# A change to a kernel

A Trainium2 kernel in raw Bass. Each change is traced through the code before it is run; then its result is given, and at the end why.

## The inputs

From the reference program:

~~~python
D_MODEL = 1024
BATCH = 1
SEQ = 1024
DEPTH = 1
LRU_WIDTH = D_MODEL
LRU_BLOCK_W = 256
LRU_BLOCKS = LRU_WIDTH // LRU_BLOCK_W
CONV_W = 4
LRU_C = 8.0
N_HEADS = 8
HEAD_DIM = D_MODEL // N_HEADS
ATTN_WIDTH = N_HEADS * HEAD_DIM
Q_BLOCK = 128
N_GROUPS = 4
EXPERTS_PER_GROUP = 8
N_EXPERTS = N_GROUPS * EXPERTS_PER_GROUP
TOP_K = 2
D_EXPERT = D_MODEL // 2
ROUTE_BLOCK = 128
EPS = 1e-6
IN_WIDTHS = (LRU_WIDTH, LRU_WIDTH, ATTN_WIDTH, ATTN_WIDTH, ATTN_WIDTH, N_HEADS, D_MODEL, D_MODEL)
IN_WIDTH = sum(IN_WIDTHS)
kernel_name = 'hybrid_rglru_fox_hmoe'
_drawn_inputs = setup_inputs
def setup_inputs(seed: int = 0) -> dict:
    key = jax.random.key(seed)
    ks = jax.random.split(key, 23)
    f32 = jnp.float32
    def nrm(k, shape, fan_in):
        return jax.random.normal(k, shape, f32) * (fan_in ** -0.5)
    u = jax.random.uniform(ks[9], (DEPTH, LRU_WIDTH), f32, minval=0.9, maxval=0.999)
    a0 = u ** (1.0 / LRU_C)
    return {
        'x': jax.random.normal(ks[0], (BATCH, SEQ, D_MODEL), f32),
        'g_mix': 1.0 + 0.05 * jax.random.normal(ks[1], (DEPTH, D_MODEL), f32),
        'w_in': nrm(ks[2], (DEPTH, D_MODEL, IN_WIDTH), D_MODEL),
        'conv_w': nrm(ks[3], (DEPTH, CONV_W, LRU_WIDTH), CONV_W),
        'conv_b': 0.02 * jax.random.normal(ks[4], (DEPTH, LRU_WIDTH), f32),
        'w_rg_a': nrm(ks[5], (DEPTH, LRU_BLOCKS, LRU_BLOCK_W, LRU_BLOCK_W), LRU_BLOCK_W),
        'b_rg_a': 0.02 * jax.random.normal(ks[6], (DEPTH, LRU_WIDTH), f32),
        'w_rg_x': nrm(ks[7], (DEPTH, LRU_BLOCKS, LRU_BLOCK_W, LRU_BLOCK_W), LRU_BLOCK_W),
        'b_rg_x': 0.02 * jax.random.normal(ks[8], (DEPTH, LRU_WIDTH), f32),
        'lru_lambda': jnp.log(a0) - jnp.log1p(-a0),
        'b_forget': 2.0 + 0.1 * jax.random.normal(ks[10], (DEPTH, N_HEADS), f32),
        'w_lru_out': nrm(ks[11], (DEPTH, LRU_WIDTH, D_MODEL), LRU_WIDTH),
        'w_attn_out': nrm(ks[12], (DEPTH, ATTN_WIDTH, D_MODEL), ATTN_WIDTH),
        'w_out': nrm(ks[13], (DEPTH, D_MODEL, D_MODEL), D_MODEL),
        'g_ffn': 1.0 + 0.05 * jax.random.normal(ks[14], (DEPTH, D_MODEL), f32),
        'w_route_group': nrm(ks[15], (DEPTH, D_MODEL, N_GROUPS), D_MODEL),
        'b_route_group': 0.01 * jax.random.normal(ks[16], (DEPTH, N_GROUPS), f32),
        'w_route_expert': nrm(ks[17], (DEPTH, D_MODEL, N_EXPERTS), D_MODEL),
        'b_route_expert': 0.01 * jax.random.normal(ks[18], (DEPTH, N_EXPERTS), f32),
        'w_exp_gate': nrm(ks[19], (DEPTH, N_EXPERTS, D_MODEL, D_EXPERT), D_MODEL),
        'w_exp_up': nrm(ks[20], (DEPTH, N_EXPERTS, D_MODEL, D_EXPERT), D_MODEL),
        'w_exp_down': nrm(ks[21], (DEPTH, N_EXPERTS, D_EXPERT, D_MODEL), D_EXPERT),
        'g_final': 1.0 + 0.05 * jax.random.normal(ks[22], (D_MODEL,), f32),
    }
def setup_inputs(seed=0):
    import zlib
    import numpy as np
    out = dict(_drawn_inputs(seed))
    spreads = {}
    factors = {'b_rg_a': 24.215,
     'b_rg_x': 7.984,
     'b_forget': 120.216,
     'b_route_group': 5.589,
     'b_route_expert': 3.73}
    for name, (base, spread) in spreads.items():
        noise = np.random.default_rng([zlib.crc32(name.encode()), seed]).standard_normal(out[name].shape)
        drawn = base * np.exp(spread * noise) if base else spread * noise
        out[name] = jnp.asarray(drawn.astype(out[name].dtype))
    for name, factor in factors.items():
        out[name] = (out[name] * factor).astype(out[name].dtype)
    return out
~~~

## The kernel

This version passes the check below. Parts that the changes do not touch are left out, as marked.

~~~python
import concourse.bass as bass
from concourse import mybir
F32 = mybir.dt.float32
F32R = mybir.dt.float32r
I32 = mybir.dt.int32
U32 = mybir.dt.uint32
ALU = mybir.AluOpType
ACT = mybir.ActivationFunctionType
AX = mybir.AxisListType
P = 128
D = 1024
T = 1024
# ... lines 13 to 23 left out
NE = NG * EG
# ... lines 25 to 28 left out
BLK = 96
MOST = -(-T // BLK)
MAXX = 2 * T // BLK + 2 * T // BLK % 2
RAW, SPLIT = 12, 3
SLOTS = (NE + MAXX) * BLK
# ... lines 34 to 36 left out
    def put(self, name, shape, dt=F32):
        size = 4
        for n in shape[1:]:
            size *= n
        place = self.nc.alloc_sbuf_tensor_at(name, shape, dt, offset=self.at)
        self.at += (size + 31) // 32 * 32
        assert self.at <= self.end, (name, self.at, self.end)
        return place
class Steps:
    def __init__(self, engine, sem, start=0):
        self.engine, self.sem, self.start, self.n = engine, sem, start, 0
# ... lines 48 to 51 left out
class Kernel:
    def __init__(self, nc, ins, out):
# ... lines 54 to 62 left out
        self.xn_d = dram("xn_d", (T, D))
        self.slots_d = dram("slots_d", (SLOTS + BLK, 1), I32)
        self.y_d = dram("y_d", (SLOTS, D))
        self.stage_sems = []
        low, high = (nc.SBUF_PARTITION_SIZE_BYTES - nc.sbuf_bytes_remaining + 31) // 32 * 32, nc.sbuf_usable_end
        fixed = Map(nc, low, high)
        self.ident = fixed.put("ident", [P, P])
# ... lines 70 to 75 left out
        self.dest = fixed.put("dest", [P, 2, NT], I32)
        self.blocks = fixed.put("blocks", [1, 32], I32)
        mixer = Map(nc, fixed.at, high)
# ... lines 79 to 81 left out
        self.w_l = [Map(nc, low + s * 4 * KD * WB, high).put(f"w_l{s}", [P, KD, WB], F32R) for s in range(2)]
        self.act_start, self.high, self.fixed_end = mixer.at, high, fixed.at
# ... lines 84 to 94 left out
        self.e_hi, self.e_lo, self.e_used = ([self.sem(f"e_{n}{s}") for s in range(SPLIT)] for n in ("hi", "lo", "used"))
# ... lines 96 to 100 left out
        self.ps = [nc.alloc_psum_tensor(f"ps{t}", [P, 2 * HALF], F32) for t in range(4)]
    def sem(self, name):
        self.stage_sems.append(self.nc.alloc_semaphore(name))
        return self.stage_sems[-1]
# ... lines 105 to 109 left out
    def work(self):
        return Map(self.nc, self.work_start, self.high)
    def load_block(self, eng, s, p, src):
        if type(p) is not int or p > 0:
# ... lines 114 to 123 left out
    def w_block(self, w, col):
        return w.rearrange("(k p) n -> p k n", p=P)[:, :, bass.ds(col, WB)]
    def product(self, pe, ps, s, c, chunks_in=None):
        wh, wl = (w[s][:, :, c * P:(c + 1) * P] for w in (self.w_h, self.w_l))
        for k in range(KD):
            if chunks_in is not None:
# ... lines 130 to 136 left out
    def product_rows(self, pe, ps, s, tile, chunks_in=None):
        rows = slice(tile * P, (tile + 1) * P)
        for k in range(KD):
            if chunks_in is not None:
# ... lines 141 to 145 left out
    def norm_in(self):
        nc, k_ = self.nc, self
# ... lines 148 to 159 left out
        turned, high, low = self.sem("na_turned"), self.sem("na_high"), self.sem("na_low")
# ... lines 161 to 167 left out
        with nc.Block() as block:
# ... lines 169 to 175 left out
            def _(act):
# ... lines 177 to 190 left out
                for h in range(2):
                    for k in range(KD):
                        act.wait_ge(turned, h * KD + k + 1)
                        act.activation(k_.uh[:, k, h * HALF:(h + 1) * HALF], k_.ps[k % 4][:, 0:HALF], ACT.Copy,
                                       scale=k_.gm[:, k:k + 1]).then_inc(high, 1)
            @block.gpsimd
            def _(pool):
# ... lines 198 to 201 left out
                pool.affine_select(out=k_.ident[:, :], in_=k_.ones[:, :], compare_op=ALU.is_equal, fill=0.0,
# ... lines 203 to 208 left out
            def _(pe):
                pe.wait_ge(consts, 5)
                pe.wait_ge(prm_loaded, 16 * len(vectors))
                pe.transpose(turn, rows[:, :], k_.ident[:, :]).then_inc(prm_mm, 1)
                for h in range(2):
                    pe.wait_ge(scaled, 4 * h + 4)
                    for k in range(KD):
# ... lines 216 to 218 left out
                        for t in range(4):
                            mm = pe.transpose(k_.ps[k % 4][:, t * P:(t + 1) * P],
                                              xt[:, 4 * h + t, k * P:(k + 1) * P], k_.ident[:, :])
                        mm.then_inc(turned, 1)
            @block.vector
            def _(dve):
# ... lines 225 to 247 left out
                for h in range(2):
                    for k in range(KD):
                        dve.wait_ge(high, h * KD + k + 1)
# ... lines 251 to 254 left out
    def lru_qk(self):
        nc, k_ = self.nc, self
# ... lines 257 to 275 left out
        sem = self.sem
        rg_loaded, rg_hi, rg_lo = (sem(f"rg_{n}") for n in ("loaded", "hi", "lo"))
# ... lines 278 to 289 left out
        with nc.Block() as block:
# ... lines 291 to 316 left out
            def _(pool):
# ... lines 318 to 320 left out
                with pool.Fori(0, MAXX) as j:
                    pool.dma_start(k_.y_d[bass.ds(NE * BLK + BLK * j, BLK), :].rearrange("p (a n) -> p a n", n=P),
                                   zeros[0:BLK, :].unsqueeze(1).to_broadcast([BLK, D // P, P])).then_inc(filled, 16)
# ... lines 324 to 400 left out
            def _(dve):
# ... lines 402 to 408 left out
                with dve.Fori(0, turns) as i:
                    steps = Steps(dve, own, i * PER)
                    dve.wait_ge(a_done, 2 * i)
                    steps.did(dve.tensor_scalar(cur[:, :, :], k_.prm[:, bass.ds(2 * i, 2), :], 1.0, None, ALU.mult))
# ... lines 413 to 436 left out
                    for m in range(2):
# ... lines 438 to 444 left out
                        dve.tensor_tensor(k_.mix[:, bass.ds(2 * i + m, 1), :].rearrange("p a t -> p (a t)"),
# ... lines 446 to 451 left out
        nc, k_ = self.nc, self
# ... lines 453 to 510 left out
    def merge_gates(self):
        nc, k_ = self.nc, self
# ... lines 513 to 524 left out
        f_loaded, f_hi, f_lo, f_mm, sized, d_exp, one, d_ln, own, ones_set, c_hi, c_lo = (
            self.sem(f"d_{n}") for n in ("loaded", "hi", "lo", "mm", "sized", "exp", "one", "ln", "own", "ones",
                                         "c_hi", "c_lo"))
# ... lines 528 to 531 left out
        with nc.Block() as block:
# ... lines 533 to 586 left out
            def _(act):
# ... lines 588 to 590 left out
                def turn(i, last):
                    for s, c in both:
                        act.wait_ge((k_.w_first, k_.w_used)[c][s], p0 + i + 1)
                        if type(i) is not int or i > 0:
# ... lines 595 to 646 left out
    def branch_out(self, branch):
        nc, k_ = self.nc, self
# ... lines 649 to 659 left out
        loaded, gated = named("loaded"), named("gated")
# ... lines 661 to 664 left out
        with nc.Block() as block:
# ... lines 666 to 715 left out
            def _(dve):
# ... lines 717 to 720 left out
                with dve.Fori(0, n_pairs) as i:
                    k_.split_lo(dve, 1, p0 + i)
                    for s, c in both:
                        dve.wait_ge((k_.w_first, k_.w_used)[c][s], p0 + i + 1)
                        dve.wait_ge(loaded[s][c], 16 * (i + 1))
                        mix = k_.mix[:, bass.ds(4 * i + 2 * s + c, 1), :].rearrange("p a t -> p (a t)")
# ... lines 727 to 751 left out
    def attention(self):
        nc, k_ = self.nc, self
# ... lines 754 to 762 left out
        sem = self.sem
# ... lines 764 to 773 left out
        def back(i, n, by):
            if n - by >= 0:
                return (i, n - by) if n - by < tiles else None
            return None if type(i) is int and i == 0 else (i - 1, n - by + tiles)
# ... lines 778 to 785 left out
        def later(engine, semaphore, count):
            if type(count) is not int or count > 0:
                engine.wait_ge(semaphore, count)
        with nc.Block() as block:
# ... lines 790 to 816 left out
            def _(pe):
# ... lines 818 to 833 left out
                def turn(i, n):
                    pe.wait_ge(scaled, tiles * i + n + 1)
                    for st in of_tile[n]:
                        _, kb, m = parts[st]
                        later(pe, lo, len(parts) * i + st - 1)
                        for j in range(m):
                            mm = pe.transpose(turned(st)[:, j * P:(j + 1) * P],
                                              sb[n % SB][:, (kb + j) * P:(kb + j + 1) * P], k_.ident[:, :])
# ... lines 842 to 865 left out
            def _(act):
                def high(i, n):
# ... lines 868 to 882 left out
                def step(i, n):
                    if tile := back(i, n, 2):
                        high(*tile)
# ... lines 886 to 925 left out
    def project(self):
        nc, k_ = self.nc, self
# ... lines 928 to 940 left out
        with nc.Block() as block:
# ... lines 942 to 970 left out
            def _(dve):
# ... lines 972 to 977 left out
                def turn(i, last):
                    for s in range(2):
                        for t in range(NT):
# ... lines 981 to 984 left out
                            part = k_.x2[:, t, bass.ds(WB * (2 * i + s), WB)]
# ... lines 986 to 992 left out
    def route(self):
        nc, k_, ins = self.nc, self, self.ins
        low = Map(nc, self.fixed_end, self.work_start)
        self.e_raw = [low.put(f"e_raw{r}", [P, 4, HALF]) for r in range(RAW)]
        self.e_l = [Map(nc, self.fixed_end + r * 16 * HALF, self.high).put(f"e_l{r}", [P, 4, HALF], F32R)
                    for r in range(RAW)]
        high = Map(nc, self.x2_end, self.high)
        self.e_h = [high.put(f"e_h{r}", [P, 4, HALF], F32R) for r in range(SPLIT)]
        self.split_end = high.at
        self.raw_end = low.at
        work = Map(nc, self.raw_end, self.work_start)
        put, sem = work.put, self.sem
        NL = NG + NE
        g_b, b_r, w_r = put("rt_g", [P, D]), put("rt_b", [P, NL]), put("rt_w", [P, KD, NL])
        xn = [high.put(f"rt_xn{b}", [P, D]) for b in range(2)]
        xt = high.put("rt_xt", [P, KD, 2 * P])
        by_expert = put("rt_by_expert", [NL, T])
        zeros = put("rt_zeros", [BLK, NE + MAXX + 1], I32)
# ... lines 1011 to 1017 left out
        tok = put("rt_tok", [P, NT], I32)
# ... lines 1019 to 1022 left out
        jj, before, which = put("rt_jj", [1, NX, NE]), put("rt_before", [1, NX, NE]), put("rt_which", [1, NX])
# ... lines 1024 to 1032 left out
        with nc.Block() as block:
            @block.sync
            def _(sp):
# ... lines 1036 to 1042 left out
                sp.dma_start(k_.slots_d.rearrange("(p n) a -> p (n a)", p=BLK), zeros[:, :]).then_inc(filled, 16)
# ... lines 1044 to 1046 left out
                with sp.Fori(0, tiles) as i:
                    for b in range(2):
                        sp.wait_ge(scaled, 2 * i + b + 1)
                        sp.dma_start(k_.xn_d[bass.ds((2 * i + b) * P, P), :], xn[b][:, :]).then_inc(stored[b], 16)
# ... lines 1051 to 1056 left out
            def _(pool):
# ... lines 1058 to 1064 left out
                iota(e_base[:, :, :], [[0, NT], [BLK, NE]], 0, 0)
                iota(limit[:, :, :], [[0, NE], [BLK, MOST - 1]], BLK, 0)
# ... lines 1067 to 1073 left out
                for s in range(2):
                    pool.wait_ge(dest_out, s + 1)
                    for t in range(NT):
                        pool.indirect_dma_start(
                            out=k_.slots_d, out_offset=bass.IndirectOffsetOnAxis(ap=k_.dest[:, s, t:t + 1], axis=0),
                            in_=tok[:, t:t + 1], in_offset=None).then_inc(scattered, 16)
                pool.wait_ge(scattered, 16 * 2 * NT)
            @block.tensor
            def _(pe):
                pe.wait_ge(in_sem, 16 * 5)
                with pe.Fori(0, tiles) as i:
                    for b in range(2):
                        pe.wait_ge(scaled, 2 * i + b + 1)
                        pe.wait_ge(copied, 2 * i)
                        for k in range(KD):
                            mm = pe.transpose(k_.ps[b][:, k * P:(k + 1) * P], xn[b][:, k * P:(k + 1) * P], k_.ident[:, :])
                        mm.then_inc(turned, 1)
                    pe.wait_ge(copied, 2 * i + 2)
                    for k in range(KD):
                        mm = pe.matmul(k_.ps[2][0:NL, bass.ds(2 * P * i, 2 * P)], w_r[:, k, :], xt[:, k, :],
# ... lines 1094 to 1096 left out
                for t in range(NT):
                    mm = pe.transpose(k_.ps[3][:, t * NL:(t + 1) * NL], by_expert[:, t * P:(t + 1) * P],
                                      k_.ident[0:NL, 0:NL])
# ... lines 1100 to 1109 left out
            def _(act):
# ... lines 1111 to 1122 left out
                for m in range(SPLIT):
                    k_.piece_hi(act, (0, 0, m))
            @block.vector
            def _(dve):
# ... lines 1127 to 1129 left out
                with dve.Fori(0, tiles) as i:
                    for b in range(2):
# ... lines 1132 to 1134 left out
                        dve.scalar_tensor_tensor(out=xn[b][:, :], in0=k_.x2[:, bass.ds(t, 1), :].rearrange("p a n -> p (a n)"),
                                                 scalar=rstd[:, bass.ds(t, 1)], in1=g_b[:, :], op0=ALU.mult,
# ... lines 1137 to 1179 left out
                dve.wait_ge(exped, 2)
                did(dve.tensor_scalar(inv[:, :], ex[:, :], 1.0, None, ALU.add))
                did(dve.reciprocal(inv[:, :], inv[:, :]))
                tt(k_.wgt[:, 0, :], inv[:, :], gsum[:, :], ALU.mult)
                tt(k_.wgt[:, 1, :], k_.wgt[:, 0, :], ex[:, :], ALU.mult)
                dve.wait_ge(rank_mm, 1)
                did(dve.tensor_copy(cnt[:, :], k_.ps[0][:, NT * NE:(NT + 1) * NE]))
                tt(over[:, :, :], cnt[:, :].unsqueeze(2).to_broadcast([P, NE, MOST - 1]), limit[:, :, :], ALU.is_gt)
                did(dve.tensor_reduce(extra[:, :], over[:, :, :], AX.X, ALU.add))
                did(dve.tensor_tensor_scan(ends[:, :], k_.ones[:, 0:NE], extra[:, :], 0.0, ALU.mult, ALU.add))
                tt(shift[:, :], ends[:, :], extra[:, :], ALU.subtract)
                did(dve.tensor_scalar(shift[:, :], shift[:, :], float(BLK), float(BLK * (NE - 1)), ALU.mult, ALU.add))
                tt(shift[:, :], shift[:, :], e_base[:, 0, :], ALU.subtract)
                rank = k_.ps[0][:, 0:NT * NE].rearrange("p (t e) -> p t e", e=NE)
                did(dve.tensor_scalar(eq[:, :, :], rank, float(BLK), None, ALU.is_ge))
                tt(eq[:, :, :], eq[:, :, :], shift[:, :].unsqueeze(1).to_broadcast([P, NT, NE]), ALU.mult)
                tt(e_base[:, :, :], e_base[:, :, :], rank, ALU.add)
                tt(e_base[:, :, :], e_base[:, :, :], eq[:, :, :], ALU.add)
                for s, oh in enumerate((oh1, oh2)):
                    tt(oh[:, :, :], oh[:, :, :], e_base[:, :, :], ALU.mult)
                    did(dve.tensor_reduce(dst[:, :], oh[:, :, :], AX.X, ALU.add))
                    dve.tensor_copy(k_.dest[:, s, :], dst[:, :]).then_inc(dest_out, 1)
                tt(before[:, :, :], ends[0:1, :].unsqueeze(1).to_broadcast([1, NX, NE]), jj[:, :, :], ALU.is_le)
                did(dve.tensor_reduce(which[:, :], before[:, :, :], AX.X, ALU.add))
                did(dve.tensor_scalar(which[:, :], which[:, :], float(NE - 1), None, ALU.min))
                did(dve.tensor_copy(k_.blocks[:, 0:NX], which[:, :]))
                did(dve.tensor_copy(k_.blocks[:, NX:NX + 1], ends[0:1, NE - 1:NE]))
                for m in range(SPLIT):
                    k_.piece_lo(dve, (0, 0, m))
    def raw_slot(self, piece):
        j, b, m = piece
        return (6 * b + m) % RAW, j // 2 + (6 * b + m) // RAW
    def loads_of(self, j):
        rest = ((6, "down", 0, j), (7, "down", 1, j), (8, "up", 0, j + 1), (9, "up", 1, j + 1),
                (10, "gate", 0, j + 2), (11, "gate", 1, j + 2))
        return rest if type(j) is not int or j < NE - 2 else rest[:4]
    def load_piece(self, eng, piece, kind, half, e, first=False):
        j, b, m = piece
        if not first:
            eng.wait_ge(self.e_used[m % SPLIT], 2 * j + m // SPLIT + 1 - RAW // SPLIT)
        w = self.ins["w_exp_" + kind][0][e].rearrange("(k p) n -> p k n", p=P)
        src = w[:, :, half * HALF:(half + 1) * HALF] if kind == "down" else w[:, 4 * half:4 * half + 4, :]
        slot, _ = self.raw_slot(piece)
        eng.dma_start(self.e_raw[slot][:, :, :], src).then_inc(self.e_in[slot], 16)
    def piece_hi(self, act, piece):
        j, b, m = piece
        slot, before = self.raw_slot(piece)
        act.wait_ge(self.e_in[slot], 16 * (before + 1))
        used = 2 * j + m // SPLIT
        if type(used) is not int or used > 0:
            act.wait_ge(self.e_used[m % SPLIT], used)
        act.activation(self.e_h[m % SPLIT][:, :, :], self.e_raw[slot][:, :, :], ACT.Copy).then_inc(self.e_hi[m % SPLIT], 1)
    def piece_lo(self, dve, piece):
        j, b, m = piece
        slot, _ = self.raw_slot(piece)
        dve.wait_ge(self.e_hi[m % SPLIT], 2 * j + m // SPLIT + 1)
        dve.tensor_tensor(self.e_l[slot][:, :, :], self.e_raw[slot][:, :, :],
                          self.e_h[m % SPLIT][:, :, :].bitcast(F32), ALU.subtract).then_inc(self.e_lo[m % SPLIT], 1)
    def piece_done(self, eng, piece):
        j, b, m = piece
        eng.wait_ge(self.e_used[m % SPLIT], 2 * j + m // SPLIT + 1)
    def piece_products(self, pe, ps, rows_h, rows_l, piece, first_piece, last_piece):
        j, b, m = piece
        slot, _ = self.raw_slot(piece)
        pe.wait_ge(self.e_lo[m % SPLIT], 2 * j + m // SPLIT + 1)
        w_h, w_l = self.e_h[m % SPLIT], self.e_l[slot]
        for k in range(4):
            for x, w, first, last in ((rows_h, w_h, k == 0, False), (rows_h, w_l, False, False),
                                      (rows_l, w_h, False, k == 3)):
                mm = pe.matmul(ps, x[:, k, :], w[:, k, :], start=first and first_piece, stop=last and last_piece)
        mm.then_inc(self.e_used[m % SPLIT], 1)
    def experts(self):
        nc, k_ = self.nc, self
        work, high = Map(nc, self.raw_end, self.work_start), Map(nc, self.split_end, self.high)
        xg = [high.put(f"e_xg{b}", [BLK, D]) for b in range(2)]
        xt_h = [work.put(f"e_xth{b}", [P, KD, BLK], F32R) for b in range(2)]
        xt_l = [work.put(f"e_xtl{b}", [P, KD, BLK], F32R) for b in range(2)]
        silu = work.put("e_silu", [BLK, FE])
        hid = work.put("e_hid", [BLK, FE])
        y_sb = [high.put(f"e_y{b}", [BLK, D]) for b in range(2)]
# ... lines 1260 to 1266 stand in the diff
        by_chunk = lambda ps: ps.rearrange("p (k t) -> p k t", t=P)[:, :, 0:BLK]
        ps_x, ps_h = by_chunk(k_.ps[0][:, :]), by_chunk(k_.ps[2][:, 0:HALF])
# ... lines 1269 to 1286 stand in the diff
            for k in range(KD):
                mm = pe.transpose(ps_x[:, k, :], xg[b][:, k * P:(k + 1) * P], ident)
            mm.then_inc(x_mm, 1)
        def gate(pe, j, b, half, piece):
            if half == 0:
                pe.wait_ge(x_lo, j + 1)
                pe.wait_ge(silu_out, j)
            ks = slice(4 * half, 4 * half + 4)
            k_.piece_products(pe, ps_g, xt_h[b][:, ks, :], xt_l[b][:, ks, :], piece, half == 0, half == 1)
        def up(pe, j, b, half, piece):
            if half == 0:
                pe.wait_ge(hid_out, j)
            ks = slice(4 * half, 4 * half + 4)
            k_.piece_products(pe, ps_u, xt_h[b][:, ks, :], xt_l[b][:, ks, :], piece, half == 0, half == 1)
        def turn_h(pe, j):
            pe.wait_ge(hid_out, j + 1)
            pe.wait_ge(h_lo, j)
            for k in range(4):
                mm = pe.transpose(ps_h[:, k, :], hid[:, k * P:(k + 1) * P], ident)
            mm.then_inc(h_mm, 1)
        def down(pe, j, half, piece):
            if half == 0:
                pe.wait_ge(h_lo, j + 1)
                pe.wait_ge(y_out, j)
            k_.piece_products(pe, ps_y[:, half * HALF:(half + 1) * HALF], ht_h, ht_l, piece, True, True)
        def x_high(act, j, b, used):
            act.wait_ge(x_mm, j + 1)
            if used is not None:
                k_.piece_done(act, used)
            act.activation(xt_h[b][:, :, :], ps_x, ACT.Copy).then_inc(x_hi, 1)
        def x_low(dve, j, b):
            dve.wait_ge(x_hi, j + 1)
            dve.tensor_tensor(xt_l[b][:, :, :], ps_x, xt_h[b][:, :, :].bitcast(F32), ALU.subtract).then_inc(x_lo, 1)
        def act_silu(act, j, gate_piece):
            k_.piece_done(act, gate_piece)
            act.wait_ge(hid_out, j)
            act.activation(silu[:, :], ps_g, ACT.Silu).then_inc(silu_out, 1)
        def hidden(dve, j, up_piece):
            dve.wait_ge(silu_out, j + 1)
            k_.piece_done(dve, up_piece)
            dve.wait_ge(h_mm, j)
            dve.tensor_tensor(hid[:, :], silu[:, :], ps_u, ALU.mult).then_inc(hid_out, 1)
        def h_high(act, j, last_down):
            act.wait_ge(h_mm, j + 1)
            if last_down is not None:
                k_.piece_done(act, last_down)
            act.activation(ht_h[:, :, :], ps_h, ACT.Copy).then_inc(h_hi, 1)
        def h_low(dve, j):
            dve.wait_ge(h_hi, j + 1)
            dve.tensor_tensor(ht_l[:, :, :], ps_h, ht_h[:, :, :].bitcast(F32), ALU.subtract).then_inc(h_lo, 1)
        def rows_out(act, j, b, down_piece):
            k_.piece_done(act, down_piece)
            act.wait_ge(y_stored[b], 16 * (j // 2))
            act.activation(y_sb[b][:, :], ps_y[:, :], ACT.Copy).then_inc(y_out, 1)
            act.wait_ge(y_out, j + 1)
            act.dma_start(k_.y_d[bass.ds(BLK * j, BLK), :], y_sb[b][:, :]).then_inc(y_stored[b], 16)
        def in_pairs(engine, body, from_pair, to_pair):
            with engine.Fori(from_pair, to_pair) as i:
                for b in range(2):
                    body(2 * i + b, b)
        def beyond(engine, body):
            n = engine.value_load(k_.blocks[0:1, n_over:n_over + 1], min_val=0, max_val=MAXX)
            with engine.If(0 < n):
                with engine.Fori(0, MAXX // 2) as i:
                    for b in range(2):
                        with engine.If(2 * i + b < n):
                            body(NE + 2 * i + b, b, 2 * i + b)
            return n
        listed = lambda engine, at, most: engine.value_load(k_.blocks[0:1, bass.ds(at, 1)], min_val=0, max_val=most)
        with nc.Block() as block:
            @block.sync
            def _(sp):
                def body(j, b):
                    for m, kind, half, e in k_.loads_of(j):
                        k_.load_piece(sp, (j, b, m), kind, half, e)
                body(1, 1)
                in_pairs(sp, body, 1, NE // 2 - 1)
                body(NE - 2, 0)
                for m in (4, 5):
                    k_.load_piece(sp, (NE - 1, 1, m), "down", m - 4, NE - 1)
                def other(j, b, t):
                    e = listed(sp, t, NE - 1)
                    for m in range(6):
                        k_.load_piece(sp, (j, b, m), ("gate", "up", "down")[m // 2], m % 2, e)
# ... lines 1371 to 1387 stand in the diff
                def body(j, b):
                    turn_x(pe, j + 1, 1 - b)
                    up(pe, j, b, 0, (j, b, 2))
                    up(pe, j, b, 1, (j, b, 3))
                    gate(pe, j + 1, 1 - b, 0, (j, b, 4))
                    turn_h(pe, j)
                    gate(pe, j + 1, 1 - b, 1, (j, b, 5))
                    for h in range(2):
                        down(pe, j, h, (j, b, 6 + h))
                in_pairs(pe, body, 0, NE // 2 - 1)
                body(NE - 2, 0)
                j, b = NE - 1, 1
                for h in range(2):
                    up(pe, j, 1, h, (j, b, 2 + h))
                turn_h(pe, j)
                for h in range(2):
                    down(pe, j, h, (j, b, 4 + h))
                def other(j, b, t):
                    turn_x(pe, j, b)
                    for h in range(2):
                        gate(pe, j, b, h, (j, b, h))
                    for h in range(2):
                        up(pe, j, b, h, (j, b, 2 + h))
                    turn_h(pe, j)
                    for h in range(2):
                        down(pe, j, h, (j, b, 4 + h))
                beyond(pe, other)
            @block.scalar
            def _(act):
                x_high(act, 0, 0, None)
                k_.piece_hi(act, (0, 0, SPLIT))
                def body(j, b, first=False):
                    act_silu(act, j, (j, b, -1) if not first else (0, 0, 1))
                    x_high(act, j + 1, 1 - b, (j, b, -3) if not first else None)
                    k_.piece_hi(act, (j, b, 4))
                    for m in (5, 6):
                        k_.piece_hi(act, (j, b, m))
                    h_high(act, j, (j, b, 1) if not first else None)
                    for m in (7, 8, 9):
                        k_.piece_hi(act, (j, b, m))
                    rows_out(act, j, b, (j, b, 7))
                body(0, 0, True)
                body(1, 1)
                in_pairs(act, body, 1, NE // 2 - 1)
                body(NE - 2, 0)
                j, b = NE - 1, 1
                act_silu(act, j, (j, b, -1))
                for m in (4, 5):
                    k_.piece_hi(act, (j, b, m))
                h_high(act, j, (j, b, 1))
                rows_out(act, j, 1, (j, b, 5))
                def other(j, b, t):
                    k_.piece_hi(act, (j, b, 0))
                    x_high(act, j, b, (j, b, -3))
                    for m in (1, 2, 3):
                        k_.piece_hi(act, (j, b, m))
                    act_silu(act, j, (j, b, 1))
                    for m in (4, 5):
                        k_.piece_hi(act, (j, b, m))
                    h_high(act, j, (j, b, -1))
                    rows_out(act, j, b, (j, b, 5))
# ... lines 1449 to 1454 stand in the diff
                    x_low(dve, j + 1, 1 - b)
                    k_.piece_lo(dve, (j, b, 4))
                    k_.piece_lo(dve, (j, b, 5))
                    hidden(dve, j, (j, b, 3))
                    k_.piece_lo(dve, (j, b, 6))
                    h_low(dve, j)
                    for m in (7, 8, 9):
                        k_.piece_lo(dve, (j, b, m))
                in_pairs(dve, body, 0, NE // 2 - 1)
                body(NE - 2, 0)
                j, b = NE - 1, 1
                k_.piece_lo(dve, (j, b, 4))
                hidden(dve, j, (j, b, 3))
                k_.piece_lo(dve, (j, b, 5))
                h_low(dve, j)
                def other(j, b, t):
                    k_.piece_lo(dve, (j, b, 0))
                    x_low(dve, j, b)
                    for m in (1, 2, 3, 4):
                        k_.piece_lo(dve, (j, b, m))
                    hidden(dve, j, (j, b, 3))
                    k_.piece_lo(dve, (j, b, 5))
                    h_low(dve, j)
                beyond(dve, other)
    def combine(self):
        nc, k_ = self.nc, self
        work = Map(nc, self.fixed_end, self.work_start)
        RING = 4
        yg = [[work.put(f"cb_y{r}{s}", [P, D]) for s in range(2)] for r in range(RING)]
        ob = [work.put(f"cb_o{b}", [P, D]) for b in range(2)]
        g_b, square = work.put("cb_g", [P, D]), work.put("cb_square", [P, D])
        total, mean, rstd, power = (work.put(f"cb_{n}", [P, NT]) for n in ("total", "mean", "rstd", "power"))
        sem = self.sem
        got = [[sem(f"cb_got{r}{s}") for s in range(2)] for r in range(RING)]
        g_in, const, first, added, squared, averaged, powered, normed = (
            sem("cb_" + n) for n in ("g", "const", "first", "added", "squared", "averaged", "powered", "normed"))
        stored = [sem(f"cb_stored{b}") for b in range(2)]
        with nc.Block() as block:
            @block.gpsimd
            def _(pool):
                pool.memset(power[:, :], -0.5).then_inc(const, 1)
                pool.wait_ge(const, 1)
                def root(t):
                    pool.wait_ge(averaged, t + 1)
                    pool.tensor_tensor(rstd[:, t:t + 1], mean[:, t:t + 1], power[:, t:t + 1], ALU.pow).then_inc(powered, 1)
                for t in range(NT):
                    if t >= RING:
                        pool.wait_ge(added, t - RING + 1)
                    for s in range(2):
                        pool.indirect_dma_start(
                            out=yg[t % RING][s][:, :], out_offset=None, in_=k_.y_d,
                            in_offset=bass.IndirectOffsetOnAxis(ap=k_.dest[:, s, t:t + 1], axis=0))\
                            .then_inc(got[t % RING][s], 16)
                    if t >= RING - 1:
                        root(t - RING + 1)
                for t in range(NT - RING + 1, NT):
                    root(t)
            @block.sync
            def _(sp):
                sp.dma_start(g_b[:, :], k_.ins["g_final"].partition_broadcast(P)).then_inc(g_in, 16)
                for t in range(NT):
                    sp.wait_ge(normed, t + 1)
                    sp.dma_start(k_.out[t * P:(t + 1) * P, :], ob[t % 2][:, :]).then_inc(stored[t % 2], 16)
                for b in range(2):
                    sp.wait_ge(stored[b], 16 * NT // 2)
            @block.scalar
            def _(act):
                for t in range(NT):
                    act.wait_ge(added, t + 1)
                    act.activation(square[:, :], k_.x2[:, t, :], ACT.Square, accum_out=total[:, t:t + 1]).then_inc(squared, 1)
                    act.wait_ge(squared, t + 1)
            @block.vector
            def _(dve):
                def averages(t):
                    dve.wait_ge(squared, t + 1)
                    dve.tensor_scalar(mean[:, t:t + 1], total[:, t:t + 1], 1.0 / D, EPS, ALU.mult, ALU.add)\
                        .then_inc(averaged, 1)
                def norm(t):
                    dve.wait_ge(powered, t + 1)
                    if t >= 2:
                        dve.wait_ge(stored[t % 2], 16 * (t // 2))
                    dve.scalar_tensor_tensor(out=ob[t % 2][:, :], in0=k_.x2[:, t, :], scalar=rstd[:, t:t + 1],
                                             in1=g_b[:, :], op0=ALU.mult, op1=ALU.mult).then_inc(normed, 1)
                dve.wait_ge(g_in, 16)
                for t in range(NT):
# ... lines 1540 to 1573 left out
~~~

## The check

Each version is built for the chip and then run in the instruction-level simulator with its race detector on. The run must end, and the outputs must be finite and agree with the reference within bounds. A version can fail by a data race, a semaphore race, a deadlock, NaN or inf, wrong values, a read of memory that it has not written, or a refusal by the build. The simulator fills memory that was never written with NaN and refuses most reads of bytes that still belong to an earlier tile. The race detector takes semaphore waits and drains, with what follows from them, as order. Queue order serves between TensorE's matmuls and transposes, except in the row-tile case below; on another engine it does not order a compute instruction's write after an earlier compute instruction's read, whatever the distance. It also counts as data races, when nothing orders them, two engines on one PSUM bank and 32-partition quadrant, reads included; two matmuls from different row tiles of one tiling mode into one bank and quadrant; and two Pool instructions in which different Q7 cores both read or both write the same 16 partitions, the cores being counted from each operand's start partition. A wait on an engine's compute instruction covers its earlier compute instructions. Most reads of SBUF or PSUM bytes last written under another tensor's name are refused, padding included.

## Change 1, to the kernel above

~~~diff
--- before.py
+++ after.py
@@ -1260,7 +1260,10 @@
         ht_h = high.put("e_hth", [P, 4, BLK], F32R)
         ht_l = high.put("e_htl", [P, 4, BLK], F32R)
         idx = [high.put(f"e_idx{b}", [BLK, 1], I32) for b in range(2)]
+        rows_i, rows_f = high.put("e_rows_i", [NE, BLK], I32), high.put("e_rows_f", [NE, BLK])
+        slots_i = high.put("e_slots_i", [BLK, NE], I32)
         sem = self.sem
+        rows_in, rows_made, rows_turned, first_slots = (sem("e_" + n) for n in ("rows_in", "rows_f", "rows_mm", "slots"))
         idx_in, gathered, y_stored = ([sem(f"e_{n}{b}") for b in range(2)] for n in ("idx", "gathered", "stored"))
         x_mm, x_hi, x_lo, silu_out, hid_out, h_mm, h_hi, h_lo, y_out = (
             sem("e_" + n) for n in ("x_mm", "x_hi", "x_lo", "silu", "hid", "h_mm", "h_hi", "h_lo", "y_out"))
@@ -1269,18 +1272,18 @@
         ps_g, ps_u, ps_y = k_.ps[1][0:BLK, 0:HALF], k_.ps[1][0:BLK, HALF:2 * HALF], k_.ps[3][0:BLK, :]
         ident = k_.ident[0:BLK, 0:BLK]
         n_over = MAXX
+        def gather(pool, j, b, slots):
+            if type(j) is not int or j >= 2:
+                pool.wait_ge(x_mm, j - 1)
+            if slots is None:
+                pool.wait_ge(gathered[1 - b], 16 * ((j + 1) // 2))
+                pool.wait_ge(idx_in[b], 16 * (j // 2 - NE // 2 + 1))
+                load_slots(pool, j + 1, 1 - b)
+                slots = idx[b][:, 0:1]
+            pool.indirect_dma_start(out=xg[b][:, :], out_offset=None, in_=k_.xn_d,
+                                    in_offset=bass.IndirectOffsetOnAxis(ap=slots, axis=0)).then_inc(gathered[b], 16)
         def load_slots(pool, j, b):
             pool.dma_start(idx[b][:, :], k_.slots_d[bass.ds(BLK * j, BLK), :]).then_inc(idx_in[b], 16)
-        def gather(pool, j, b):
-            if not (type(j) is int and j < 2):
-                pool.wait_ge(x_mm, j - 1)
-            if not (type(j) is int and j < 1):
-                pool.wait_ge(gathered[1 - b], 16 * ((j + 1) // 2))
-            pool.wait_ge(idx_in[b], 16 * (j // 2 + 1))
-            load_slots(pool, j + 1, 1 - b)
-            pool.indirect_dma_start(out=xg[b][:, :], out_offset=None, in_=k_.xn_d,
-                                    in_offset=bass.IndirectOffsetOnAxis(ap=idx[b][:, 0:1], axis=0))\
-                .then_inc(gathered[b], 16)
         def turn_x(pe, j, b):
             pe.wait_ge(gathered[b], 16 * (j // 2 + 1))
             pe.wait_ge(x_lo, j)
@@ -1371,17 +1374,21 @@
                 beyond(sp, other)
             @block.gpsimd
             def _(pool):
-                load_slots(pool, 0, 0)
-                gather(pool, 0, 0)
-                gather(pool, 1, 1)
-                in_pairs(pool, lambda j, b: gather(pool, j, b), 1, NE // 2)
-                n = beyond(pool, lambda j, b, t: gather(pool, j, b))
+                pool.dma_start(rows_i[:, :], k_.slots_d[0:NE * BLK, :].rearrange("(j r) a -> j (r a)", r=BLK))\
+                    .then_inc(rows_in, 16)
+                pool.wait_ge(first_slots, 1)
+                for j in range(NE):
+                    gather(pool, j, j % 2, slots_i[:, j:j + 1])
+                load_slots(pool, NE, 0)
+                n = beyond(pool, lambda j, b, t: gather(pool, j, b, None))
                 pool.wait_ge(y_stored[0], 16 * (NE // 2 + (n + 1) // 2))
                 pool.wait_ge(y_stored[1], 16 * (NE // 2 + n // 2))
-                pool.wait_ge(idx_in[0], 16 * (NE // 2 + n // 2 + 1))
-                pool.wait_ge(idx_in[1], 16 * (NE // 2 + (n + 1) // 2))
+                pool.wait_ge(idx_in[0], 16 * (n // 2 + 1))
+                pool.wait_ge(idx_in[1], 16 * ((n + 1) // 2))
             @block.tensor
             def _(pe):
+                pe.wait_ge(rows_made, 1)
+                pe.transpose(k_.ps[2][0:BLK, 0:NE], rows_f[:, :], k_.ident[0:NE, 0:NE]).then_inc(rows_turned, 1)
                 turn_x(pe, 0, 0)
                 for h in range(2):
                     gate(pe, 0, 0, h, (0, 0, h))
@@ -1449,6 +1456,10 @@
                 beyond(act, other)
             @block.vector
             def _(dve):
+                dve.wait_ge(rows_in, 16)
+                dve.tensor_copy(rows_f[:, :], rows_i[:, :]).then_inc(rows_made, 1)
+                dve.wait_ge(rows_turned, 1)
+                dve.tensor_copy(slots_i[:, :], k_.ps[2][0:BLK, 0:NE]).then_inc(first_slots, 1)
                 x_low(dve, 0, 0)
                 k_.piece_lo(dve, (0, 0, SPLIT))
                 def body(j, b):
~~~

### Trace

1. The diff, hunk by hunk.
 - Allocations: `rows_i` [32, 96] I32, `rows_f` [32, 96] F32 and `slots_i` [96, 32] I32 in the `high` map, and four semaphores `rows_in`, `rows_made`, `rows_turned`, `first_slots`.
 - `gather` takes `slots`. With `None` it uses `idx[b]`, `idx_in[b]` and `gathered[1 - b]`. With a column it only waits on `x_mm` and issues the indirect DMA into `xg[b]`.
 - Pool: one DMA fills `rows_i`, 32 static gathers follow, then `load_slots(pool, NE, 0)`, the loop beyond, and new final counts on `idx_in`.
 - PE: a leading transpose of `rows_f` into `ps[2][0:96, 0:32]`.
 - DVE: two leading copies, `rows_i` to `rows_f` and `ps[2]` to `slots_i`.

2. Constants. NE is 4 * 8 = 32 and BLK is 96. 2T // BLK is 2048 // 96 = 21, so MAXX is 22. SLOTS is 54 * 96 = 5184, and `slots_d` has 5280 rows.

3. The source of `rows_i`: `k_.slots_d[0:NE * BLK, :].rearrange("(j r) a -> j (r a)", r=BLK)` covers rows 0..3071 as [32, 96], so element (j, r) is slot 96j + r. Are all of these written? In `route` the DMA from `zeros` [96, 55] covers 96 * 55 = 5280 entries, the whole tensor. Tokens are scattered over it and Pool waits `scattered` to 16 * 2 * NT. The old `load_slots` read the same tensor in this same block, after the route block. All 32 x 96 destination words are written before `rows_in` reaches 16, which is the full DMA increment.

4. The setup chain, by value. DVE waits `rows_in` 16, copies to `rows_f`, and raises `rows_made` to 1. PE waits 1, transposes, and raises `rows_turned` to 1. DVE waits 1, copies to `slots_i`, and raises `first_slots` to 1. Pool waits 1. Does any link wait for a later one? The Pool DMA comes before its wait, PE has nothing before its wait, and DVE has only these lines before `x_low`. ACT starts on `x_mm`, which follows the first gather, and SP's loads do not feed this chain. There is no cycle.

5. Operand legality. The transpose input is [32, 96] F32 in SBUF, the identity is [32, 32] F32, and the output is [96, 32] F32 in PSUM. The output uses 128 bytes of one bank. The shapes match in.T, with K = 32 and M = 96. The DVE copy from PSUM has one PSUM input and writes I32 to SBUF. The Trainium skill lets VectorE read PSUM and says GpSimd cannot; Pool here reads only the SBUF `slots_i`. Token numbers run 0..1023, exact in fp32 and exact back to I32. `slots_i[r, j]` equals slot 96j + r, so column j lists block j's 96 rows.

6. Does the new use of `ps[2]` collide with `ps_h`, which is `k_.ps[2][:, 0:HALF]`? The first `turn_h` waits `hid_out` 1. DVE raises that in `hidden(dve, 0, ...)`, after the copy to `slots_i`, and a wait on an engine's compute instruction covers its earlier compute instructions. So the read is ordered before the overwrite. That also settles the K = 32 transpose against the K = 96 ones: the new write was seen by DVE through `rows_turned` before `hid_out`, so the order does not rest on the PE queue. Meanwhile PE works in `ps[0]` and `ps[1]`, which are other banks, and ACT reads `ps_h` only after `h_mm`.

7. Static gathers.
 - j = 0 writes `xg[0]` and j = 1 writes `xg[1]`, without an `x_mm` wait.
 - j = 2 waits `x_mm` >= 1, which is `turn_x` of block 0 done.
 - j = 17 waits 16, which covers block 15, the last user of `xg[1]`.
 - j = 31 waits 30, which covers block 29.

 The overwrite of `xg[b]` is therefore ordered. Removing the wait on `gathered[1 - b]` leaves two gathers in flight. Do they share anything? They have separate buffers and semaphores, read-only `xn_d`, and read-only `slots_i` after `first_slots`. On one semaphore, gather j + 2 follows `x_mm` j + 1, which PE raises after its own wait `gathered[b]` 16 * (j // 2 + 1). No increment of a later gather can meet an earlier wait.

8. Can Pool deadlock by holding 32 gathers? At j = 2 it waits for `turn_x(0)`, which needs only gather 0. In general gather j needs turn j - 2. PE's body j calls `turn_x(j + 1)`, which needs gather j + 1 and therefore turn j - 1, already past in program order. It closes.

9. The overflow loop. `load_slots(NE, 0)` writes `idx[0]`, which has no earlier accessor in this block, and `idx_in[0]` goes to 16.
 - j = 32: `x_mm` >= 31; `gathered[1]` >= 16 * 16 = 256, the sixteen odd gathers 1..31; `idx_in[0]` >= 16 * (16 - 16 + 1) = 16. Then `idx[1]` is loaded with block 33.
 - j = 33: `gathered[0]` >= 16 * 17 = 272, the seventeen even gathers 0..32, so `idx[0]` is free; `idx_in[1]` >= 16. `idx[0]` is loaded with block 34.
 - j = 42: `gathered[1]` >= 16 * 21 = 336, the odd gathers 1..41; `idx_in[0]` >= 16 * 6 = 96, the loads of 32, 34, .., 42.
 - j = 53: `load_slots(54)` reads rows 5184..5279, the last 96 of `slots_d`.

 Each `idx_in[b]` count is waited for before the next load on that parity, so two loads never share a semaphore in flight.

10. The final counts. Loads are of blocks 32..32 + n. Even ones number n // 2 + 1 and odd ones (n + 1) // 2. For n = 0 that is 16 and 0; for n = 3, 32 and 32; for n = 22, 192 and 176. These match both new lines. The `y_stored` lines are unchanged, and rows are still stored once per block, so they match too.

11. Names and slots. `e_rows_f` and `e_slots` are semaphore names, and `e_rows_f` is also a tensor. Is that refused? The unchanged code already has `put("e_silu", ...)` beside a semaphore `"e_" + "silu"`, so this sharing is one the build accepts. All three new tensors are written in full before any read: `rows_i` by DMA, the other two by DVE over their whole shapes. None aliases `e_raw` or `e_h`, as they lie after `idx` in `high`.

12. Space and semaphore budget. The growth is 384 + 384 + 128 = 896 bytes in `high`, whose start comes from left-out lines, so the total cannot be formed. Four more semaphores join a count that is also not printed. Both remain as small residual risks.

13. Weighing. No fault was found in order, counts, shapes or values. The riskiest new access is the transpose into `ps[2]`, the bank of `ps_h`, and `pe.wait_ge(hid_out, j + 1)` in `turn_h` closes it. The reuse of `xg` is closed by `pool.wait_ge(x_mm, j - 1)`. The forecast is a pass, with the unseen space and semaphore totals as the main doubt.

Verdict before the run: it passes the check (chance of passing: 88 in 100).

### Result

The version was refused by the build.

~~~text
negative_wait: it waits on a semaphore against a negative constant, or a register that may be negative, for which a chip waits for ever: leave such a wait out: ['Pool_tmp_6618', 'Pool_tmp_6651']
loaded_wait: it waits on a semaphore against a value that is loaded from memory and that nothing bounds; a chip waits for ever on a negative one: load it with value_load(min_val=, max_val=), which asserts them, or wait against max(value, 0): ['Pool_tmp_6618', 'Pool_tmp_6651']
~~~

## Trying a fix

Both lines of the message name the same two Pool registers, `Pool_tmp_6618` and `Pool_tmp_6651`: wait values that the build cannot bound from below. The change's new register wait with a subtraction is `pool.wait_ge(idx_in[b], 16 * (j // 2 - NE // 2 + 1))`. `beyond` traces it twice, for b = 0 and 1, likely the two registers. There j is `NE + 2 * i + b`, so the true value is 16 * (i + 1), 16 to 176, never negative. The form takes 16 from a floor-divided register, and the build evidently cannot recover that bound. The old `16 * (j // 2 + 1)` only added. The kept `j - 1` has no division, and the final counts on `n` only add to a value with `min_val=0`. A repair must supply the count without the subtraction: `beyond` already hands over `2 * i + b` as `t`, which the new lambda drops.

~~~diff
--- before.py
+++ after.py
@@ -1273,10 +1273,10 @@
         ident = k_.ident[0:BLK, 0:BLK]
         n_over = MAXX
-        def gather(pool, j, b, slots):
+        def gather(pool, j, b, slots, t=None):
             if type(j) is not int or j >= 2:
                 pool.wait_ge(x_mm, j - 1)
             if slots is None:
                 pool.wait_ge(gathered[1 - b], 16 * ((j + 1) // 2))
-                pool.wait_ge(idx_in[b], 16 * (j // 2 - NE // 2 + 1))
+                pool.wait_ge(idx_in[b], 16 * (t // 2 + 1))
                 load_slots(pool, j + 1, 1 - b)
                 slots = idx[b][:, 0:1]
@@ -1381,5 +1381,5 @@
                     gather(pool, j, j % 2, slots_i[:, j:j + 1])
                 load_slots(pool, NE, 0)
-                n = beyond(pool, lambda j, b, t: gather(pool, j, b, None))
+                n = beyond(pool, lambda j, b, t: gather(pool, j, b, None, t))
                 pool.wait_ge(y_stored[0], 16 * (NE // 2 + (n + 1) // 2))
                 pool.wait_ge(y_stored[1], 16 * (NE // 2 + n // 2))
~~~

With `t` equal to `2 * i + b` and i from 0, `16 * (t // 2 + 1)` is built from non-negative terms and has the intended values: 16 for blocks 32 and 33, 176 for 52 and 53. `turn_x` already waits on such a form in PE's paired loop from 0. No count, order or allocation changes. The main risk is that the named registers belong to the final waits on `n`, or that the simulator finds a fault the refusal hid. Chance of passing: 88 in 100.

The patched version passed the check.

The run confirms that the refusal came from the form of this one wait, since the final counts on `n` were left as they were and the version passed. It does not show how the build bounds a register. The patch quiets the check and removes no fault that a chip would meet: the refused wait already had a positive value on every trip, the counts are the same numbers, no order is added and no part of the change is given up. Supplying the count without the subtraction was also not the only repair, as the try has it: the message offers a wait against `max(value, 0)` as well. No other printed wait needs mending. The patched version was not run on a chip.

## Why change 1 failed

The rule that decides comes from the message: a wait must not be against "a register that may be negative", and what counts is what the build can bound, not the value that each trip has. Before the change, `16 * (j // 2 + 1)` subtracted nothing from a non-negative `j`. The wording "loaded from memory" fits less closely, as this count comes from the loop index and not from `n`.

On a chip. The build refuses this version, so no program exists and nothing reaches a chip.

The trace in hindsight. Step 9 fell short. Its numbers are correct, but it assumed that a count which is positive on every trip is also accepted as positive, and never asked whether the build can bound the expression when `j` is a register.

The printed code offered a hint: `beyond` already hands its callback `t`, the index that starts at zero, and the new lambda drops it. That `pool.wait_ge(x_mm, j - 1)` still stands in the patched version shows that not every subtraction is refused; likely its constant folds to 31 + 2i + b, with no division in between. Step 13's forecast of a pass falls with step 9, and the doubts of step 12 about space and semaphores did not come true. The counts in steps 7 to 10 recount correctly.

To carry over. When a change rebases a semaphore count inside a register loop, check that the wait expression is visibly non-negative to the build, not only that its values are. A subtraction after a floor division of a register is the form to suspect. An index that starts at zero avoids it, and the message also offers a wait against `max(value, 0)`.
